# A change to a kernel

A Trainium2 kernel in raw Bass. Each change is traced through the code before it is run; then its result is given, and at the end why.

## The inputs

From the reference program:

~~~python
D_MODEL = 2048
BATCH = 1
SEQ = 256
DEPTH = 2
N_MEM = 256
HEAD_DIM = 128
N_MEM_HEADS = 4
MEM_W = N_MEM_HEADS * HEAD_DIM
MIX_W = D_MODEL - MEM_W
DN_HEADS = MIX_W // HEAD_DIM
DN_CHUNK = 64
CONV_W = 5
GM_GROUPS = MIX_W // HEAD_DIM
GM_CHUNK = 128
FFN_HIDDEN = 4 * D_MODEL
N_MIXERS = 2
N_DN_LAYERS = (DEPTH + 1) // 2
N_GM_LAYERS = DEPTH // 2
DN_IN = 4 * MIX_W + 4 * DN_HEADS + MEM_W
GM_IN = 2 * MIX_W + MEM_W
RMS_EPS = 1e-6
L2_EPS = 1e-6
kernel_name = "bidir_hybrid_deltanet_gmlp_memxattn"
_drawn_inputs = setup_inputs
def setup_inputs(seed: int = 0) -> dict:
    key = jax.random.key(seed)
    ks = jax.random.split(key, 24)
    f32 = jnp.float32
    nrm = lambda k, shape, scale: jax.random.normal(k, shape, f32) * scale
    gain = lambda k, shape: 1.0 + 0.05 * jax.random.normal(k, shape, f32)
    dt = jnp.exp(jax.random.uniform(ks[5], (N_DN_LAYERS, 2, DN_HEADS), f32)
                 * (np.log(0.1) - np.log(0.001)) + np.log(0.001))
    return {
        "x": nrm(ks[0], (BATCH, SEQ, D_MODEL), 1.0),
        "mem": nrm(ks[1], (BATCH, N_MEM, D_MODEL), 1.0),
        "mem_norm_g": gain(ks[2], (D_MODEL,)),
        "tok_norm_g": gain(ks[3], (DEPTH, D_MODEL)),
        "dn_w_in": nrm(ks[4], (N_DN_LAYERS, D_MODEL, DN_IN), D_MODEL ** -0.5),
        "dn_conv_w": nrm(ks[6], (N_DN_LAYERS, CONV_W, 3 * MIX_W), CONV_W ** -0.5),
        "dn_a_log": jnp.log(jax.random.uniform(ks[7], (N_DN_LAYERS, 2, DN_HEADS), f32, 1.0, 16.0)),
        "dn_dt_bias": dt + jnp.log(-jnp.expm1(-dt)),
        "dn_out_norm_g": gain(ks[8], (N_DN_LAYERS, HEAD_DIM)),
        "gm_w_in": nrm(ks[9], (N_GM_LAYERS, D_MODEL, GM_IN), D_MODEL ** -0.5),
        "gm_v_norm_g": gain(ks[10], (N_GM_LAYERS, MIX_W)),
        "gm_w_s": nrm(ks[11], (N_GM_LAYERS, GM_GROUPS, GM_CHUNK, GM_CHUNK), 0.5 * GM_CHUNK ** -0.5),
        "gm_b_s": gain(ks[12], (N_GM_LAYERS, GM_GROUPS, GM_CHUNK)),
        "mem_w_kv": nrm(ks[13], (DEPTH, D_MODEL, 2 * MEM_W), D_MODEL ** -0.5),
        "tok_w_out": nrm(ks[14], (DEPTH, MIX_W + MEM_W, D_MODEL), (MIX_W + MEM_W) ** -0.5),
        "ffn_norm_g": gain(ks[15], (DEPTH, D_MODEL)),
        "ffn_w1": nrm(ks[16], (DEPTH, D_MODEL, FFN_HIDDEN), D_MODEL ** -0.5),
        "ffn_w2": nrm(ks[17], (DEPTH, FFN_HIDDEN, D_MODEL), FFN_HIDDEN ** -0.5),
        "final_norm_g": gain(ks[18], (D_MODEL,)),
    }
def setup_inputs(seed=0):
    import zlib
    import numpy as np
    out = dict(_drawn_inputs(seed))
    spreads = {}
    factors = {'mem_norm_g': 8.0, 'gm_v_norm_g': 21.964, 'gm_b_s': 11.13, 'dn_out_norm_g': 3.748}
    for name, (base, spread) in spreads.items():
        noise = np.random.default_rng([zlib.crc32(name.encode()), seed]).standard_normal(out[name].shape)
        drawn = base * np.exp(spread * noise) if base else spread * noise
        out[name] = __import__('jax').numpy.asarray(drawn.astype(out[name].dtype))
    for name, factor in factors.items():
        out[name] = (out[name] * factor).astype(out[name].dtype)
    return out
~~~

## The kernel

This version passes the check below. Parts that the changes do not touch are left out, as marked.

~~~python
from contextlib import ExitStack
from itertools import chain
import numpy as np
import concourse.bass as bass
from concourse import mybir
F32 = mybir.dt.float32
F32R = mybir.dt.float32r
ACT = mybir.ActivationFunctionType
ALU = mybir.AluOpType
AX = mybir.AxisListType
P = 128
D = 2048
SEQ = 256
HD = 128
NH = 12
MIX = NH * HD
# ... lines 17 to 22 left out
SLOTS = 8
EPS = 1e-6
LEVELS = (2, 4, 8, 16, 32, 64)
# ... lines 26 to 32 stand in the diff
    i = np.arange(P)
    upper = i[:, None] <= i[None, :]
    c = np.zeros((P, C_ALL), np.float32)
    c[:, C_ID:C_ID + P] = np.eye(P)
    c[:, C_UP:C_UP + P] = upper
    c[:, C_LO:C_LO + P] = upper.T
    c[:, C_BIGF:C_BIGF + P] = np.where(upper, 0.0, BIG)
    c[:, C_BIGB:C_BIGB + P] = np.where(upper.T, 0.0, BIG)
    first = (i[:, None] % 2 == 1) & (i[None, :] == i[:, None] - 1)
    c[:, C_M1L:C_M1L + P] = -first.astype(np.float32)
    c[:, C_M1T:C_M1T + P] = -first.T.astype(np.float32)
    c[:, C_ONE:C_ONE + P] = 1.0
    j = np.arange(HALF)
# ... lines 46 to 51 stand in the diff
R_FFN = (27, 62)
R_GM = 51
B_QM, B_DN, B_GM = 2, 3, 53
B_DN1 = B_DN + 3
B_Z2 = B_DN1 + 10
LATE = ("z", "e0", "e1", "q", "k", "v")
B_OUT = (17, 60)
# ... lines 59 to 65 stand in the diff
DV = DI + 6 * (V_LEVEL + 1)
DQ = DI + 6 * (Q_LEVEL + 1) + 2
DFT = DI + 6 * len(LEVELS) + 4
# ... lines 69 to 71 left out
A_KT1 = A_DN + 2 * DN_AUX
A_DN2 = A_KT1 + 4
DMA0, DMA2 = DF, DI
# ... lines 75 to 80 left out
A_WS = A_TN1 + 8
# ... lines 82 to 85 left out
A_RS = (A_RS0, A_FN1 + 8)
# ... lines 87 to 99 left out
def encoder_trunk(nc, x, mem, x_columns, mem_columns, mem_gain_columns, consts, tok_norm_g, dn_w_in, dn_conv_w, dn_a_log, dn_dt_bias,
                  dn_out_norm_g, gm_w_in, gm_v_norm_g, gm_w_s, gm_b_s, mem_w_kv, tok_w_out, ffn_norm_g,
                  ffn_w1, ffn_w2, final_norm_g, out):
    ctx = ExitStack()
    sem_of = {}
    def sem(name):
        if name not in sem_of:
            sem_of[name] = ctx.enter_context(nc.semaphore(name))
        return sem_of[name]
    def sb(stack, name, shape, dt=F32):
        return stack.enter_context(nc.sbuf_tensor(name, shape, dt))
    with ctx:
        cst = sb(ctx, "cst", [P, C_ALL])
        dn = ExitStack()
# ... lines 114 to 119 stand in the diff
        pairY = sb(dn, "pairY", [P, 2, 4, P])
        gall = sb(dn, "gall", [P, 2 * G_ROWS, NH])
        gs = sb(dn, "gs", [P, 2 * G_ROWS, 4])
        gx = sb(dn, "gx", [P, 96])
# ... lines 124 to 126 left out
        ss = sb(dn, "ss", [P, 3, 2, 4])
        rs = sb(dn, "rs", [P, 3, 2, 4])
        before = ExitStack()
# ... lines 130 to 135 stand in the diff
        late = ExitStack()
        xn_late = sb(late, "xn_late", [P, 2, D])
        relu = sb(late, "relu", [P, 2, 2, NB])
        mixers = ExitStack()
        q_mem = sb(mixers, "q_mem", [P, 2, NB])
        q_memT = sb(mixers, "q_memT", [P, 4, SEQ])
        vg = sb(mixers, "vg", [P, 2, MIX])
        ug = sb(mixers, "ug", [P, 2, MIX])
        ws = sb(mixers, "ws", [P, NH, P])
        wsT = sb(mixers, "wsT", [P, NH, P])
        vgain = sb(mixers, "vgain", [P, MIX])
        mixers.close()
        hid_hi = sb(late, "hid_hi", [P, 32, SEQ], F32R)
# ... lines 149 to 155 left out
        raw = sb(ctx, "raw", [P, SLOTS, NB])
        xT = sb(ctx, "xT", [P, KT, 2, SEQ], F32R)
        xT_hi, xT_lo = xT[:, :, 0], xT[:, :, 1]
        over_h = ExitStack()
        late_mem = sb(over_h, "late_mem", [P, 2, 8, SEQ], F32R)
        over_h.close()
        h = sb(ctx, "h", [P, 2, D])
        memKT = sb(ctx, "memKT", [P, 2, 4, SEQ])
        memV = sb(ctx, "memV", [P, 2, 2, NB])
        mix = sb(ctx, "mix", [P, 2, MIX])
        gains = sb(ctx, "gains", [P, N_SMALL])
        conv_w = sb(ctx, "conv_w", [P, 180])
        stat = sb(ctx, "stat", [P, 2, 2])
# ... lines 169 to 182 stand in the diff
        conv_rows = tok[0:90, 1, 0, 0:256].rearrange("p (a c) -> p a c", a=2)
        wg = kqT[:].rearrange("p a h t -> p (a h t)")[:, 0:KT * 48].rearrange("p (k n) -> p k n", n=48)
        ktok = Y[:].rearrange("p d (m h) i -> p d m (h i)", m=2)
        proj = projections[:, 0:3 * 2 * NB].rearrange("p (x m c) -> p x m c", x=3, m=2)
        padded = SEQ + CONV - 1
        qk_pad = r1[:, 0:8 * padded].rearrange("p (x c t) -> p x c t", x=2, c=4)
        qk_conv = r1[:, 8 * padded:8 * padded + 8 * SEQ].rearrange("p (x c t) -> p x c t", x=2, c=4)
# ... lines 190 to 192 left out
        NT = r1[:, 0:2048].rearrange("p (d m h i) -> p d m h i", d=2, m=2, h=4)
        XL = r1[:, 2048:4096].rearrange("p (d m h i) -> p d m h i", d=2, m=2, h=4)
        XoddT = r1[:, 4096:5120].rearrange("p (d c i) -> p d c i", d=2, c=4)
        XT0 = r1[:, 5120:6144].rearrange("p (m h i) -> p m h i", m=2, h=4)
        Xodd = r1[:, 5120:6144].rearrange("p (d x j) -> p d x j", d=2, x=8)
        Wmat = [XT0, XL[:, 1]]
# ... lines 199 to 206 stand in the diff
        kdec = [by_head(tok[:, 1, d]) for d in range(2)]
        v_tok = [by_head(tok[:, 2, m]) for m in range(2)]
        mem_cols = r1[:, 0:4096].rearrange("p (k t) -> p k t", k=KT)
        x_cols = h[:].rearrange("p m (k t) -> p (m k) t", k=KT // 2)
        early_rows = [attnT[:].rearrange("p a b h i -> p (a b h i)"), state_out[:].rearrange("p a b n -> p (a b n)")]
# ... lines 212 to 216 left out
        up_T = relu[:].rearrange("p j m (f t) -> p j (m f) t", f=2)
# ... lines 218 to 224 left out
        ident = cst[:, C_ID:C_ID + P]
        ones = cst[:, C_ONE:C_ONE + P]
# ... lines 227 to 239 left out
        def filled(e, n, rounds=0):
            e.wait_ge(aux_filled[n % 4], rounds + (n // 4 + 1))
        def drained(e, n, rounds=0):
            e.wait_ge(aux_drained[n % 4], rounds + (n // 4 + 2))
# ... lines 244 to 256 left out
        def freed(ins, n):
            return ins.then_inc(aux_drained[n % 4], 1)
# ... lines 259 to 274 left out
        def _(sp):
# ... lines 276 to 306 left out
            def load_rows(src, name, piece):
                m, half = piece // 2, piece % 2
                cols = slice(half * (D // 2), (half + 1) * (D // 2))
                sp.dma_start(early_rows[m][:, cols], src[0, m * P:(m + 1) * P, cols]).then_inc(sem(f"{name}{m}"), 16)
# ... lines 311 to 322 left out
            for s in range(SLABS):
                load_mem_pair(s)
                load(mem_w_kv[0], 0, 0, 0, s)
                if s == 3:
                    sp.dma_start(cst[:, 0:P], consts[:, 0:P]).then_inc(sem("identity_loaded"), 16)
# ... lines 328 to 340 left out
            sp.dma_start(cst[:, P:], consts[:, P:]).then_inc(sem("consts_loaded"), 16)
# ... lines 342 to 389 left out
            sp.dma_start(vgain[:], gm_v_norm_g[0:1].broadcast_to([P, MIX])).then_inc(sem("vgain_loaded"), 16)
# ... lines 391 to 395 left out
            sp.dma_start(final_gain, final_norm_g.rearrange("(a d) -> a d", a=1)
                         .broadcast_to([P, D])).then_inc(sem("final_gain_loaded"), 16)
# ... lines 398 to 405 left out
        def _(pe):
# ... lines 407 to 446 left out
            def first_up(layer):
                for s in range(SLABS):
                    drained(pe, ffn_fill[layer][s])
# ... lines 450 to 453 left out
            def transposes(n, pieces, rounds=0):
                may_fill(pe, n, rounds)
                for col, src in pieces:
                    w = src.shape[0]
                    t = pe.transpose(aux[n % 4][0:src.shape[1], col:col + w], src, cst[0:w, C_ID:C_ID + w])
                t.then_inc(aux_filled[n % 4], 1)
# ... lines 460 to 462 left out
            def block_steps(B, R, fill=None):
                for s in range(SLABS):
                    if fill is not None:
                        drained(pe, fill[s])
# ... lines 467 to 507 left out
            def gates():
# ... lines 509 to 515 left out
                drained(pe, n)
# ... lines 517 to 520 left out
                n = A_GATE + 2
# ... lines 522 to 524 left out
                b = aux[n % 4]
                for m in range(2):
                    row = 2 * (G_G + m)
                    for d, c in ((0, C_UP), (1, C_LO)):
                        pe.matmul(b[:, m * 24 + d * 12:m * 24 + d * 12 + 12], cst[:, c:c + P],
                                  gall[:, row + d, :], start=True, stop=True)
# ... lines 531 to 536 stand in the diff
                    pe.wait_ge(result_drained[m], R + 3)
                for hp in range(2):
                    pair_transposes(n0 + hp, q, hp)
                yield
                for m in range(2):
                    for hp in range(2):
                        n = n0 + 2 + 2 * m + hp
                        drained(pe, n0 + hp)
                        may_fill(pe, n)
                        for k in range(2):
                            mm = pe.matmul(aux[n % 4][:, k * 256:(k + 1) * 256], qT[:, 2 * hp + k, m * P:(m + 1) * P],
# ... lines 548 to 556 left out
                for hp in range(2):
                    n = n0 + 10 + hp
                    drained(pe, n0 + 6 + 2 * hp)
                    drained(pe, n0 + 7 + 2 * hp)
# ... lines 561 to 568 left out
            def deltanet(g, base, rnd, roomy=False):
                at = lambda n: base + n + (0 if roomy else last_shift(n))
                bank = lambda n: aux[at(n) % 4]
                fill = lambda n: may_fill(pe, at(n), rnd)
                have = lambda n: drained(pe, at(n), rnd)
                done = lambda mm, n: mm.then_inc(aux_filled[at(n) % 4], 1)
# ... lines 575 to 584 left out
                def by_tokens(X, n0):
                    src = kqT[:, X] if X < 2 else conv[X]
# ... lines 587 to 599 left out
                yield
                mix_pairs(0, 1)
                yield
# ... lines 603 to 609 stand in the diff
                for m in range(2):
                    for hp in range(2):
                        n = DG + 2 * m + hp
                        fill(n)
                        for k in range(2):
                            hh = 2 * hp + k
                            mm = pe.matmul(bank(n)[:, k * 256:(k + 1) * 256], kqT[:, 1, hh, m * P:(m + 1) * P],
                                           kqT[:, 0:2, hh, m * P:(m + 1) * P], start=True, stop=True)
                        done(mm, n)
# ... lines 619 to 622 left out
                for m in range(2):
                    have(DG + 2 * m)
                    have(DG + 2 * m + 1)
                    for d in range(2):
                        transposes(at(DH + 2 * m + d), [(k * P, NT[:, d, m, k, :]) for k in range(4)], rnd)
# ... lines 628 to 631 left out
                for l, s in enumerate(LEVELS):
                    even = lambda c, d: XL[:, d, c // 2, 2 * (c % 2):2 * (c % 2) + 2, :].rearrange(
                        "p h (b two s) -> p h b two s", two=2, s=s)[:, :, :, 0, :]
                    for d in range(2):
                        pe.wait_ge(sem("odd_rows_ready"), g * 2 * len(LEVELS) + (2 * l + d + 1))
                        if l == 0:
# ... lines 638 to 644 stand in the diff
                    for d in range(2):
                        pe.wait_ge(sem("odd_columns_ready"), g * 2 * len(LEVELS) + (2 * l + d + 1))
                        transposes(at(level_aux(l, d, "XT")),
                                   [(c * P, two_of(Xodd, d, c)) for c in range(4)], rnd)
                    yield
                    for d in range(2):
                        have(level_aux(l, d, "Y"))
                        have(level_aux(l, d, "XT"))
# ... lines 653 to 724 left out
            def projection_part(part, t, R):
                for n in range(4):
                    for j, p in enumerate(part):
                        if p < 6:
                            drained(pe, mix_fill[0][p])
# ... lines 730 to 742 left out
            def ffn(layer, next_steps, next_fill=None):
                for half in range(2):
# ... lines 745 to 751 left out
                    if half == 0:
                        for n in range(4):
                            drained(pe, A_RS[layer] - n)
# ... lines 755 to 795 left out
            def mixing():
# ... lines 797 to 801 left out
                for q in range(3):
                    drained(pe, A_WS + q)
# ... lines 804 to 821 left out
            def out_block(n):
                for s in range(SLABS):
                    if s < 6:
                        drained(pe, mix_fill[1][s])
# ... lines 826 to 841 left out
        def _(act):
# ... lines 843 to 847 left out
            def head(B):
# ... lines 849 to 878 left out
            def copy_aux(n, dst, src):
                filled(act, n)
                freed(act.activation(dst, src, ACT.Copy), n)
# ... lines 882 to 906 left out
            def memory_result(b):
                dst = ktok[:, b // 2, 0, :] if b % 2 == 0 else memV[:, b // 2, 0, :]
# ... lines 909 to 915 left out
            def early_steps():
                for step in range(3 * SLABS):
# ... lines 918 to 924 left out
                    if step == SMALL_STEP + 1:
                        n = A_SMALL
                        filled(act, n)
                        act.activation(gains[:, KT:], aux[n % 4][:, 0:N_SMALL - KT], ACT.Copy).then_inc(sem("other_gains"), 1)
# ... lines 929 to 946 left out
            def gates():
# ... lines 948 to 959 left out
                act.activation(gall[:, 2 * G_EGC:2 * G_EGC + 4, :].rearrange("p r h -> p (r h)"),
                               gx[:, 0:48], ACT.Exp).then_inc(sem("gate_exps"), 1)
                act.activation(gall[:, 2 * G_EKD:2 * G_EKD + 4, :].rearrange("p r h -> p (r h)"),
                               gtmp[:, 0].rearrange("p m c -> p (m c)"), ACT.Exp).then_inc(sem("gate_exps"), 1)
                yield
            def attention(layer, n0):
                qT, prob, probT = (buffers[layer][k] for k in ("qT", "prob", "probT"))
                for hp in range(2):
                    copy_aux(n0 + hp, qT[:, 2 * hp:2 * hp + 2, :], src=pair(n0 + hp))
                yield
                for j in range(4):
                    n = n0 + 2 + j
                    act.wait_ge(sem("score_max"), 8 * layer + 2 * (j + 1))
                    for k in range(2):
                        c = 2 * j + k
                        e = act.activation(prob[:, j // 2, 2 * (j % 2) + k, :], aux[n % 4][:, k * SEQ:(k + 1) * SEQ],
# ... lines 976 to 978 left out
                        else:
                            freed(e, n)
# ... lines 981 to 990 left out
            def deltanet(g, base, rnd, roomy=False):
                at = lambda n: base + n + (0 if roomy else last_shift(n))
                fil = lambda n: filled(act, at(n), rnd)
                bank = lambda n: aux[at(n) % 4]
                halves = lambda n: bank(n)[:].rearrange("p (k t) -> p k t", k=2)
                free = lambda ins, n: freed(ins, at(n))
# ... lines 997 to 1044 left out
                for f in range(4):
                    drained(act, at(DF + f), rnd)
                    act.activation(NT[:, f // 2, f % 2], NT[:, f // 2, f % 2], ACT.Exp).then_inc(sem("decay_ready"), 1)
# ... lines 1048 to 1053 left out
                def odd_rows(s):
                    for d in range(2):
                        act.activation(NTodd[:, d].rearrange("p x (b s) -> p x b s", s=s),
                                       NT[:, d].rearrange("p m h (b two s) -> p (m h) b two s", two=2, s=s)[:, :, :, 1, :],
                                       ACT.Copy).then_inc(sem("odd_rows_ready"), 1)
# ... lines 1059 to 1065 stand in the diff
                    drained(act, at(DG + 2 * m + 1), rnd)
                    drained(act, at(DH + 2 * m + 1), rnd)
                odd_rows(LEVELS[0])
# ... lines 1069 to 1071 left out
                for l, s in enumerate(LEVELS):
                    for d in range(2):
                        if l > 0:
                            drained(act, at(level_aux(l - 1, d, "XY")), rnd)
# ... lines 1076 to 1082 stand in the diff
                    for d in range(2):
                        n = level_aux(l, d, "XT")
                        fil(n)
                        free(act.activation(XoddT[:, d].rearrange("p c i -> p (c i)"), bank(n)[:], ACT.Copy), n)
                    if l + 1 < len(LEVELS):
                        odd_rows(LEVELS[l + 1])
# ... lines 1089 to 1108 left out
                for d in range(2):
                    drained(act, at(DO2 + d), rnd)
# ... lines 1111 to 1156 left out
            def first_up(layer):
                for t in range(SLABS):
                    split(B_FFN[layer] + (t + 2) // 8, (t + 2) % 8)
                    if t == SLABS - 3:
                        norm_known(act, (N_FFN0, N_FFN1)[layer])
                        for m in range(2):
# ... lines 1163 to 1169 stand in the diff
                act.wait_ge(sem("hidden_split"), n + 1)
                result(act, B)
                for f in range(4):
                    act.activation(up_T[:, j, f, :], up_bank(R_FFN[layer], j, f)[:, 0:SEQ], ACT.Copy
# ... lines 1174 to 1176 left out
            def hidden(layer, half, it, j):
                act.wait_ge(sem("squared"), half * 8 + it * 2 + (16 * layer + j + 1))
                act.activation(hid_hi[:, bass.ds(it * 8 + 4 * j, 4), :], up_T[:, j], ACT.Copy).then_inc(sem("hidden_hi"), 1)
# ... lines 1180 to 1214 left out
            def block_squares(i, tokens=range(2)):
                for m in tokens:
# ... lines 1217 to 1219 left out
                    act.activation(relu[:, i % 2, m], h[:, m, i * NB:(i + 1) * NB], ACT.Square, scale=D ** -0.5,
                                   accum_out=parts[:, m, i:i + 1]).then_inc(sem("block_squares"), 1)
            def values(b):
                def drain():
                    dst, i = (vg, b) if b < 3 else (ug, b - 4)
# ... lines 1225 to 1231 left out
            def mixing():
# ... lines 1233 to 1235 left out
                for q in range(3):
                    copy_aux(A_WS + q, wsT[:, 4 * q:4 * q + 4, :],
                             src=aux[(A_WS + q) % 4][:].rearrange("p (k t) -> p k t", k=4))
# ... lines 1239 to 1270 left out
        def _(dve):
# ... lines 1272 to 1283 left out
            def head(B):
# ... lines 1285 to 1302 left out
            def sum_squares(src, junk, m, k=0):
                dve.tensor_tensor_reduce(out=junk, in0=src, in1=src, scale=1.0, scalar=0.0, op0=ALU.mult,
                                         op1=ALU.add, accum_out=stat[:, k, m:m + 1]).then_inc(sem(f"squares_summed{m}"), 1)
# ... lines 1306 to 1321 left out
            def over(v, n):
                return v.unsqueeze(1).broadcast_to([P, n, v.shape[1]])
# ... lines 1324 to 1343 left out
            def memory_result(b):
                dst = ktok[:, b // 2, 1, :] if b % 2 == 0 else memV[:, b // 2, 1, :]
                return lambda: copy_result(b, b % 2, 1, dst, N_MEM)
            def early_steps():
                for step in range(3 * SLABS):
# ... lines 1349 to 1361 left out
                    if step == GATE_SPLIT_STEP:
                        dve.wait_ge(sem("gate_hi"), 1)
                        dve.tensor_tensor(wg_lo[:], wg, wg_hi[:].bitcast(F32), ALU.subtract).then_inc(sem("gate_weights_split"), 1)
# ... lines 1365 to 1367 left out
            def gates():
# ... lines 1369 to 1371 left out
                dve.tensor_copy(gate_T[0:96, :], aux[n % 4][0:96, 0:SEQ]).then_inc(sem("gate_half"), 1)
# ... lines 1373 to 1388 left out
                drained(dve, n)
                dve.wait_ge(sem("gate_rows_loaded"), 32)
                dve.tensor_tensor(gtmp[:, 0], gt[:, :, 0:24], over(rows24[:, 1], 2), ALU.add).then_inc(steps, 1)
                dve.wait_ge(steps, 1)
                dve.tensor_scalar(gtmp[:, 1], gtmp[:, 0], -1.0, None, ALU.mult).then_inc(steps, 1)
# ... lines 1394 to 1399 left out
                dve.tensor_tensor(gtmp[:, 0], gtmp[:, 0], gtmp[:, 4], ALU.add).then_inc(steps, 1)
                dve.wait_ge(steps, 5)
                dve.tensor_tensor(gtmp[:, 0], gtmp[:, 0], over(rows24[:, 0], 2), ALU.mult).then_inc(steps, 1)
                dve.wait_ge(steps, 6)
                gm = lambda a: gall[:, 2 * a:2 * a + 4, :].rearrange("p (m d) h -> p m (d h)", m=2)
                dve.tensor_scalar(gm(G_G), gtmp[:, 0], -1.0, None, ALU.mult).then_inc(steps, 1)
                dve.tensor_scalar(gtmp[:, 3], gtmp[:, 3], 1.0, None, ALU.add).then_inc(steps, 1)
# ... lines 1407 to 1410 left out
                n = A_GATE + 2
                filled(dve, n)
                freed(dve.tensor_copy(gx[:], aux[n % 4][:, 0:96]), n)
                drained(dve, n)
                dve.tensor_copy(gm(G_GC), gx[:, 0:48].rearrange("p (m c) -> p m c", m=2)).then_inc(steps, 1)
                dve.tensor_tensor(gtmp[:, 0].rearrange("p m c -> p (m c)"), gx[:, 48:96], gx[:, 0:48], ALU.subtract
                                  ).then_inc(steps, 1)
# ... lines 1418 to 1423 stand in the diff
                yield
                for j in range(4):
                    n = n0 + 2 + j
                    filled(dve, n)
                    dve.tensor_reduce(amax[:, 2 * j:2 * j + 2], aux[n % 4][:].rearrange("p (k t) -> p k t", k=2),
                                      AX.X, ALU.max).then_inc(sem("score_max"), 1)
                    dve.wait_ge(sem("score_max"), 8 * layer + 2 * j + 1)
                    dve.tensor_scalar(nmax[:, 2 * j:2 * j + 2], amax[:, 2 * j:2 * j + 2], -(HD ** -0.5), None, ALU.mult
# ... lines 1432 to 1434 left out
                for j in range(4):
                    drained(dve, n0 + 2 + j)
# ... lines 1437 to 1446 left out
            def deltanet(g, base, rnd, roomy=False):
                at = lambda n: base + n + (0 if roomy else last_shift(n))
                fil = lambda n: filled(dve, at(n), rnd)
                have = lambda n: drained(dve, at(n), rnd)
                bank = lambda n: aux[at(n) % 4]
                heads = lambda n: by_head(bank(n)[:])
                free = lambda ins, n: freed(ins, at(n))
# ... lines 1454 to 1464 left out
                def convolve(X, *steps):
                    for i in steps:
# ... lines 1467 to 1470 left out
                        for c in range(4):
# ... lines 1472 to 1474 left out
                            dve.scalar_tensor_tensor(out=conv[X][:, c], in0=xpad[X][:, c, tap:tap + SEQ], scalar=w,
                                                     in1=conv[X][:, c], op0=ALU.mult, op1=ALU.add).then_inc(taps, 1)
                def means():
                    dve.wait_ge(sem("head_squares1"), g * 8 + 8)
                    dve.tensor_scalar(ss[:, 1], ss[:, 1], 1.0, EPS, ALU.mult, ALU.add).then_inc(sem("head_means"), 1)
# ... lines 1480 to 1521 left out
                mix_pairs(0, 1)
                yield
# ... lines 1524 to 1531 stand in the diff
                for m in range(2):
                    for hp in range(2):
                        n = DG + 2 * m + hp
                        fil(n)
                        view = bank(n)[:].rearrange("p (k two i) -> p k two i", k=2, two=2)
                        for d in range(2):
                            dve.tensor_tensor(attnT[:, d, m, 2 * hp:2 * hp + 2, :], view[:, :, 0, :],
                                              NT[:, d, m, 2 * hp:2 * hp + 2, :], ALU.mult).then_inc(sem("attn_ready"), 1)
                        dve.wait_ge(sem("attn_ready"), g * 8 + (2 * (2 * m + hp) + 2))
                        for d in range(2):
                            for k in range(2):
                                hh = 2 * hp + k
                                e = dve.scalar_tensor_tensor(out=NT[:, d, m, hh, :], in0=view[:, k, 1, :],
                                                             scalar=beta(m, d, hh), in1=NT[:, d, m, hh, :],
                                                             op0=ALU.mult, op1=ALU.mult)
# ... lines 1547 to 1552 stand in the diff
                for _ in range(1 * roomy):
                    yield
                for m in range(2):
                    n = DH + 2 * m
                    fil(n)
                    free(dve.tensor_tensor(XL[:, 0, m], heads(n), over(cst[:, C_M1L:C_M1L + P], 4), ALU.mult), n)
                    have(n)
                    dve.tensor_tensor(XL[:, 0, m], XL[:, 0, m], over(ident, 4), ALU.add).then_inc(sem("x0_vector"), 1)
# ... lines 1561 to 1563 left out
                for l, s in enumerate(LEVELS):
# ... lines 1565 to 1608 left out
                for n, kind in ((DKS, G_NEG), (DQS, G_EGC)):
                    for d in range(2):
# ... lines 1611 to 1614 left out
                        dst = v_tok[m] if n == DKS else by_head(o[:, m])
# ... lines 1616 to 1637 left out
                for m in range(2):
                    om = by_head(o[:, m])
                    dve.tensor_tensor(om, om, rows(rs[:, 2, m], P), ALU.mult).then_inc(sem("out_normed"), 1)
                for m in range(2):
                    dve.wait_ge(result_drained[m], g * 6 + (R_DN + 6))
                for m in range(2):
                    dve.wait_ge(sem("out_normed"), g * 2 + (m + 1))
                    t = mix[:, m, bass.ds(g * NB, NB)]
                    dve.tensor_tensor(t, o[:, m], t, ALU.mult).then_inc(sem("mixed"), 1)
# ... lines 1647 to 1651 left out
            def heads_stream():
                for t in range(8 * B_DN, 8 * B_DN1):
                    split((t + 2) // 8, (t + 2) % 8)
                    X = t // 8 - B_DN
# ... lines 1656 to 1658 left out
            def late_stream(g):
                for t in range(40):
# ... lines 1661 to 1669 left out
                    if t in (27, 31):
                        r = R_DN + 6 + t // 28
                        dve.wait_ge(tile_used, g * 80 + (16 * B_DN1 + 2 * t + 2))
                        for m in range(2):
                            dst = late_sums[t // 28][:, m]
# ... lines 1675 to 1697 left out
            def relu_result(layer, n, R, j):
                drained(dve, A_RS[layer])
                for f in range(4):
                    dve.wait_ge(sem("up_high"), 4 * n + (f + 1))
                    e = dve.tensor_tensor(up_T[:, j, f, :], up_T[:, j, f, :], up_bank(R_FFN[layer], j, f)[:, SEQ:], ALU.add)
# ... lines 1703 to 1705 left out
                        e.then_inc(sem("up_aux_free"), 1)
                if j == 0:
                    for m in range(2):
# ... lines 1709 to 1715 stand in the diff
                         block_steps(B_FFN[0], lambda: relu_result(0, 0, R_FFN[0], 0))))
            def add_result(B, parity, i):
                result(dve, B)
                for m in range(2):
                    t = h[:, m, bass.ds(i * NB, NB)]
                    free_result(dve.tensor_tensor(t, t, banks[2 * parity + m][:], ALU.add), m)
            def hidden(layer, half, it, j):
                dve.wait_ge(sem("hidden_hi"), half * 8 + it * 2 + (16 * layer + j + 1))
                t = bass.ds(it * 8 + 4 * j, 4)
                dve.tensor_tensor(hid_lo[:, t, :], up_T[:, j], hid_hi[:, t, :].bitcast(F32), ALU.subtract
# ... lines 1726 to 1736 left out
            def final_scale(m):
                dve.wait_ge(sem("eps_added"), 1)
                dve.wait_ge(sem("block_squares"), 7 + m)
                dve.tensor_reduce(stat[:, 0, m:m + 1], parts[:, m], AX.X, ALU.add).then_inc(sem("final_sums"), 1)
                dve.wait_ge(sem("gained"), 7 + m)
                dve.wait_ge(sem("final_rstd"), m + 1)
                for n in (2, 3):
                    t = xn_late[:, m, n * NB:(n + 1) * NB]
                    dve.tensor_scalar(t, t, rstd[:, 0, m:m + 1], None, ALU.mult).then_inc(sem(f"output_ready{m}{n}"), 1)
# ... lines 1746 to 1790 left out
            def mixing():
# ... lines 1792 to 1795 left out
                for m in range(2):
                    dve.scalar_tensor_tensor(out=vg[:, m], in0=vg[:, m], scalar=rstd[:, 1, m:m + 1], in1=vgain[:],
                                             op0=ALU.mult, op1=ALU.mult).then_inc(sem("v_normalised"), 1)
# ... lines 1799 to 1807 left out
            def gate(b):
                for m in range(2):
                    dve.wait_ge(result_drained[m], R_GM + 4 + b + 3)
                for m in range(2):
                    if b == 0:
                        for q in range(3):
                            drained(dve, A_SG + 3 * m + q)
                    t = mix[:, m, b * NB:(b + 1) * NB]
                    dve.tensor_tensor(t, t, ug[:, m, b * NB:(b + 1) * NB], ALU.mult).then_inc(sem("gated"), 1)
# ... lines 1817 to 1845 left out
        def _(pool):
            def inverse_root(dst, src, width, mult, eps, name, first):
                pool.tensor_scalar(dst, src, mult, eps, ALU.mult, ALU.add).then_inc(sem(name), 1)
                pool.wait_ge(sem(name), first + 1)
                pool.tensor_tensor(dst, dst, neg_half[:, 0:width], ALU.pow).then_inc(sem(name), 1)
# ... lines 1851 to 1855 left out
            pool.memset(zeros[:], 0.0).then_inc(sem("filled_constants"), 1)
            pool.memset(parts[:, :, 4:5], EPS).then_inc(sem("eps_added"), 1)
# ... lines 1858 to 1860 left out
            for sums in (memV[:, 1], memKT[:, 1]):
                pool.memset(sums, 0.0).then_inc(sem("late_sums_cleared"), 1)
# ... lines 1863 to 1866 left out
            pool.wait_ge(sem("gate_exps"), 6)
            for hp in range(2):
                drained(pool, A_ATT0 + 10 + hp)
# ... lines 1870 to 1879 stand in the diff
                have = lambda n: drained(pool, at(n), rnd)
                flat = lambda t: t.rearrange("p m h -> p (m h)")
                for c in (0, 2 + SEQ):
                    pool.memset(qk_pad[:, :, :, c:c + 2], 0.0).then_inc(sem("padded"), 1)
                pool.tensor_copy(gs[:], gall[:, :, bass.ds(g * 4, 4)]).then_inc(sem("group_gates"), 1)
                have(DA + 5)
# ... lines 1886 to 1906 stand in the diff
                    spread_gates(g + 1)
# ... lines 1908 to 1913 stand in the diff
            deltanet(2, A_DN2, 0)
            def square_hidden(layer, half, it, j):
                pool.wait_ge(sem("activated"), half * 8 + it * 2 + (16 * layer + j + 1))
                t = relu[:, j].rearrange("p m n -> p (m n)")
                pool.tensor_tensor(t, t, t, ALU.mult).then_inc(sem("squared"), 1)
# ... lines 1919 to 1956 left out
~~~

## The check

Each version is built for the chip and then run in the instruction-level simulator with its race detector on. The run must end, and the outputs must be finite and agree with the reference within bounds. A version can fail by a data race, a semaphore race, a deadlock, NaN or inf, wrong values, a read of memory that it has not written, or a refusal by the build. The simulator fills memory that was never written with NaN and refuses most reads of bytes that still belong to an earlier tile.

## Change 1, to the kernel above

~~~diff
--- before.py
+++ after.py
@@ -26,7 +26,9 @@
 HALF = P // 2
 BIG = 1e30
 C_ID, C_UP, C_LO, C_BIGF, C_BIGB, C_M1L, C_M1T, C_ONE, C_LEV = (0, 128, 256, 384, 512, 640, 768, 896, 1024)
-C_ALL = C_LEV + len(LEVELS) * HALF
+C_STAT, C_MOVE, C_HEAD = (C_LEV + len(LEVELS) * HALF + n for n in (0, 2, 4))
+C_ALL = C_HEAD + NH
+GATE_K = 56
 G_G, G_GC, G_EGC, G_EKD, G_BETA, G_NEG = 0, 2, 4, 6, 8, 10
 G_ROWS = 12
 def shape_constants():
@@ -46,6 +48,11 @@
     for n, s in enumerate(LEVELS):
         ok = (i[:, None] % HALF) // s == j[None, :] // s
         c[:, C_LEV + n * HALF:C_LEV + (n + 1) * HALF] = ok
+    spread, own = i < 2 * NH, (i >= 32) & (i < 32 + 2 * NH)
+    c[:, C_STAT], c[:, C_STAT + 1] = -own.astype(np.float32), spread
+    c[:, C_MOVE], c[:, C_MOVE + 1] = spread, own
+    head = np.where(spread, i, i - 32) % NH
+    c[:, C_HEAD:C_HEAD + NH] = (head[:, None] == np.arange(NH)) & (spread | own)[:, None]
     return c
 R_KV, R_QM, R_DN = 0, 2, 3
 R_OUT = (19, 58)
@@ -59,7 +66,7 @@
 B_FFN = (21, 64)
 PART_A = (0, 1, 6, 7, 2, 3)
 PART_B = (4, 5)
-A_SMALL, A_KT, A_GATE, A_ATT0, A_DN = 0, 1, 5, 8, 20
+A_SMALL, A_KT, A_GATE, A_ATT0, A_DN = 0, 1, 5, 9, 21
 ORDER = (1, 0, 2)
 DA, DD, DF, DG, DH, DI = 0, 6, 8, 12, 16, 20
 V_LEVEL, Q_LEVEL = 2, 4
@@ -114,6 +121,9 @@
         r1 = sb(dn, "r1", [P, 6192])
         tok = sb(dn, "tok", [P, 3, 2, NB])
         kqT = sb(dn, "kqT", [P, 2, 4, SEQ])
+        over_Y = ExitStack()
+        g_up = sb(over_Y, "g_up", [GATE_K, 4, 4, P], F32R)
+        over_Y.close()
         Y = sb(dn, "Y", [P, 2, 8, P])
         attnT = sb(dn, "attnT", [P, 2, 2, 4, P])
         state_out = sb(dn, "state_out", [P, 2, 2, NB])
@@ -130,6 +140,7 @@
         wg_both = sb(before, "wg_both", [P, KT, 96], F32R)
         wg_hi, wg_lo = wg_both[:, :, 0:48], wg_both[:, :, 48:96]
         gate_T = sb(before, "gate_T", [P, SEQ])
+        gate_parts = sb(before, "gate_parts", [P, 4, GATE_K], F32R)
         before.close()
         projections = sb(dn, "projections", [P, 3 * 2 * NB + 16])
         dn.close()
@@ -169,14 +180,16 @@
         rstd = sb(ctx, "rstd", [P, 2, 2])
         parts = sb(ctx, "parts", [P, 2, 5])
         neg_half = sb(ctx, "neg_half", [P, 8])
+        gate_stat = sb(ctx, "gate_stat", [GATE_K, 4, P], F32R)
         pos_half = sb(ctx, "pos_half", [P, 8])
         amax = sb(ctx, "amax", [P, 8])
         nmax = sb(ctx, "nmax", [P, 8])
         asum = sb(ctx, "asum", [P, 8])
         arec = sb(ctx, "arec", [P, 8])
         zeros = sb(ctx, "zeros", [P, HALF])
-        rstd_diag = sb(ctx, "rstd_diag", [P, 2, P])
-        rstd_row = sb(ctx, "rstd_row", [P, SEQ])
+        rstd_both = sb(ctx, "rstd_both", [P, 4, P])
+        rstd_diag, rstd_row = rstd_both[:, 0:2], rstd_both[:, 2:4].rearrange("p a t -> p (a t)")
+        gate_move = rstd_both[0:GATE_K]
         banks = [ctx.enter_context(nc.psum_tensor(f"pair{i}", [P, NB], F32)) for i in range(4)]
         aux = [ctx.enter_context(nc.psum_tensor(f"aux{i}", [P, NB], F32)) for i in range(4)]
         small_rows = tok[0:N_SMALL - KT, 0, 0, 0:P]
@@ -199,8 +212,6 @@
         S = state_out[:, 0].rearrange("p d (h i) -> p d h i", h=4)
         o = state_out[:, 1]
         NTodd = Y[:, 0].rearrange("p (d x) i -> p d (x i)", d=2).rearrange("p d (x i) -> p d x i", x=8)
-        g_up = Y[:].rearrange("p d (b h) i -> p (d b) h i", b=2)
-        g_big = state_out[:].rearrange("p a b (h i) -> p (a b) h i", h=4)
         sq = attnT[:].rearrange("p a b h i -> p (a b) h i")
         by_head = lambda t: t.rearrange("p (h i) -> p h i", h=4)
         v_new = [by_head(tok[:, 0, d]) for d in range(2)]
@@ -531,6 +542,10 @@
                     mm = pe.matmul(b[:, 48 + m * 24:72 + m * 24], ones, gall[:, row:row + 2, :], start=True, stop=True)
                 mm.then_inc(aux_filled[n % 4], 1)
                 yield
+                yield
+                pe.wait_ge(sem("gate_parts"), 4)
+                transposes(A_GATE + 3, [(f * P, gate_parts[:, f].bitcast(F32)) for f in range(4)])
+                yield
             def attention(layer, n0, R):
                 q, qT, prob, probT = (buffers[layer][k] for k in ("q", "qT", "prob", "probT"))
                 for m in range(2):
@@ -603,7 +618,7 @@
                 for f in range(4):
                     fill(DF + f)
                     pe.wait_ge(sem("gates_spread"), g * 4 + (f + 1))
-                    done(pe.matmul(bank(DF + f)[:], ones, g_up[:, f].rearrange("p h i -> p (h i)"),
+                    done(pe.matmul(bank(DF + f)[:], gate_stat[:, 2 * (f % 2) + f // 2], g_up[:, f].rearrange("p h i -> p (h i)"),
                                    start=True, stop=True), DF + f)
                 yield
                 pe.wait_ge(sem("silu_done"), g * 3 + 2)
@@ -638,7 +653,7 @@
                             if d == 0:
                                 pe.wait_ge(sem("x0_vector"), g * 2 + 2)
                             else:
-                                pe.wait_ge(sem("x0_pool"), g * 4 + 4)
+                                pe.wait_ge(sem("x0_back"), g * 4 + 4)
                         else:
                             have(level_aux(l - 1, d, "XY"))
                         product(level_aux(l, d, "Y"), lambda c: two_of(NTodd, d, c), lambda c: even(c, d), P, 4)
@@ -1059,7 +1074,7 @@
                 for m in range(2):
                     n = DH + 2 * m + 1
                     fil(n)
-                    act.wait_ge(sem("x0_pool"), g * 4 + (2 * m + 1))
+                    act.wait_ge(sem("x0_back"), g * 4 + (2 * m + 1))
                     free(act.activation(NT[:, 1, m].rearrange("p h i -> p (h i)"), bank(n)[:], ACT.Copy), n)
                 for m in range(2):
                     drained(act, at(DG + 2 * m), rnd)
@@ -1076,7 +1091,7 @@
                         elif d == 0:
                             act.wait_ge(sem("x0_vector"), g * 2 + 2)
                         else:
-                            act.wait_ge(sem("x0_pool"), g * 4 + 4)
+                            act.wait_ge(sem("x0_back"), g * 4 + 4)
                         act.activation(Xodd[:, d].rearrange("p x (b s) -> p x b s", s=s),
                                        XL[:, d].rearrange("p m h (b two s) -> p (m h) b two s", two=2, s=s)[:, :, :, 1, :],
                                        ACT.Copy).then_inc(sem("odd_columns_ready"), 1)
@@ -1163,7 +1178,7 @@
                             act.activation(rstd_diag[:, m], ident, ACT.Copy, scale=rstd[:, 0, m:m + 1]
                                            ).then_inc(sem("rstd_diagonal"), 1)
                     if t == SLABS - 1:
-                        copy_aux(A_RS[layer], rstd_row[:], src=aux[A_RS[layer] % 4][:, 0:SEQ])
+                        copy_aux(A_RS[layer], rstd_row, src=aux[A_RS[layer] % 4][:, 0:SEQ])
                         up_highs(layer, B_FFN[layer], 16 * layer, 0)
                     yield
             def up_highs(layer, B, n, j):
@@ -1418,6 +1433,23 @@
                 dve.tensor_copy(gtmp[:, 1].rearrange("p m c -> p (m c)"), gx[:, 0:48]).then_inc(steps, 1)
                 dve.wait_ge(sem("gate_exps"), 5)
                 dve.tensor_scalar(gm(G_NEG), gm(G_EGC), -1.0, None, ALU.mult).then_inc(steps, 1)
+                parts = sem("gate_parts")
+                sums = gx[:, 0:48].rearrange("p (f h) -> p f h", h=NH)
+                dve.tensor_copy(gate_parts[:, :, 24:32], zeros[:, 0:32].rearrange("p (f h) -> p f h", h=8)).then_inc(parts, 1)
+                dve.tensor_copy(gate_parts[:, :, 0:NH], sums).then_inc(parts, 1)
+                dve.wait_ge(parts, 2)
+                dve.tensor_tensor(gate_parts[:, :, NH:24], sums, gate_parts[:, :, 0:NH].bitcast(F32), ALU.subtract).then_inc(parts, 1)
+                dve.wait_ge(parts, 3)
+                dve.tensor_copy(gate_parts[:, :, 32:GATE_K], gate_parts[:, :, 0:24].bitcast(F32)).then_inc(parts, 1)
+                yield
+                yield
+                n = A_GATE + 3
+                filled(dve, n)
+                rows_of = aux[n % 4][0:GATE_K, :].rearrange("p (f i) -> p f i", f=4)
+                scalars = lambda c: (cst[0:GATE_K, c:c + 1], cst[0:GATE_K, c + 1:c + 2])
+                dve.tensor_scalar(gate_stat[:], rows_of, *scalars(C_STAT), ALU.mult, ALU.add).then_inc(sem("gate_stat"), 1)
+                dve.wait_ge(sem("gate_stat"), 1)
+                freed(dve.tensor_scalar(gate_move, rows_of, *scalars(C_MOVE), ALU.mult, ALU.add), n)
                 yield
             def attention(layer, n0):
                 prob = buffers[layer]["prob"]
@@ -1524,8 +1556,8 @@
                 means()
                 for f in range(4):
                     fil(DF + f)
-                    dve.wait_ge(sem("gates_masked"), g * 4 + (f + 1))
-                    free(dve.tensor_tensor(NT[:, f // 2, f % 2], heads(DF + f), g_big[:, f], ALU.subtract), DF + f)
+                    c = (C_BIGF, C_BIGB)[f // 2]
+                    free(dve.tensor_tensor(NT[:, f // 2, f % 2], heads(DF + f), over(cst[:, c:c + P], 4), ALU.subtract), DF + f)
                 yield
                 dve.wait_ge(sem("decay_ready"), g * 4 + 4)
                 dve.wait_ge(sem("betas_scaled"), g + 1)
@@ -1547,6 +1579,12 @@
                                 if (d, k) != (1, 1):
                                     e.then_inc(sem("n_part"), 1)
                         free(e, n)
+                    have(DG + 2 * m)
+                    have(DG + 2 * m + 1)
+                    dst = XL[:, 1, m]
+                    dve.tensor_tensor(dst, NT[:, 1, m], over(cst[:, C_M1L:C_M1L + P], 4), ALU.mult).then_inc(sem("x0_back"), 1)
+                    dve.wait_ge(sem("x0_back"), g * 4 + (2 * m + 1))
+                    dve.tensor_tensor(dst, dst, over(ident, 4), ALU.add).then_inc(sem("x0_back"), 1)
                     if m == 1:
                         attention_part()
                     yield
@@ -1709,7 +1747,7 @@
                         dve.wait_ge(result_drained[m], R + 4)
                 else:
                     dve.wait_ge(sem("up_aux_free"), 2 * n + 6)
-                dve.scalar_tensor_tensor(out=up_T[:, j], in0=up_T[:, j], scalar=0.0, in1=over(rstd_row[:], 4),
+                dve.scalar_tensor_tensor(out=up_T[:, j], in0=up_T[:, j], scalar=0.0, in1=over(rstd_row, 4),
                                          op0=ALU.max, op1=ALU.mult).then_inc(sem("activated"), 1)
             beside(refill(ffn_fill[0], GN_FFN, REFILL_OUT, 48, R_FFN[0]),
                    chain(out_part(PART_B, 8 * B_OUT[0] + 24, R_OUT[0] + 4),
@@ -1870,10 +1908,10 @@
             heads = lambda v: v.unsqueeze(2).broadcast_to([P, 4, P])
             over = lambda v: v.unsqueeze(1).broadcast_to([P, 4, P])
             def spread_gates(g):
+                chosen = cst[0:GATE_K, C_HEAD + 4 * g:C_HEAD + 4 * g + 4].unsqueeze(2).broadcast_to([GATE_K, 4, P])
                 for f in range(4):
                     d, m = f // 2, f % 2
-                    c = (C_UP, C_LO)[d]
-                    pool.tensor_tensor(g_up[:, f], over(cst[:, c:c + P]), heads(gall[:, 2 * (G_G + m) + d, g * 4:g * 4 + 4]), ALU.mult
+                    pool.tensor_tensor(g_up[:, f], gate_move[:, 2 * m + d].unsqueeze(1).broadcast_to([GATE_K, 4, P]), chosen, ALU.mult
                                        ).then_inc(sem("gates_spread"), 1)
             def deltanet(g, base, rnd, roomy=False):
                 at = lambda n: base + n + (0 if roomy else last_shift(n))
@@ -1886,21 +1924,8 @@
                 z = zeros[:, 0:2].unsqueeze(1).broadcast_to([P, 4, 2])
                 for c in (0, 2 + SEQ):
                     pool.tensor_tensor(v_pad[:, :, c:c + 2], z, z, ALU.add).then_inc(sem("v_padded"), 1)
-                pool.wait_ge(sem("head_squares1"), g * 8 + 4)
-                for f in range(4):
-                    d, m = f // 2, f % 2
-                    c = (C_BIGF, C_BIGB)[d]
-                    pool.tensor_tensor(g_big[:, f], over(cst[:, c:c + P]), heads(gall[:, 2 * (G_GC + m) + d, g * 4:g * 4 + 4]), ALU.add
-                                       ).then_inc(sem("gates_masked"), 1)
                 pool.wait_ge(sem("head_means"), g + 1)
                 pool.tensor_tensor(flat(rs[:, 1]), flat(ss[:, 1]), pos_half[:], ALU.pow).then_inc(sem("head_root"), 1)
-                for m in range(2):
-                    have(DG + 2 * m)
-                    have(DG + 2 * m + 1)
-                    dst = XL[:, 1, m]
-                    pool.tensor_tensor(dst, NT[:, 1, m], over(cst[:, C_M1L:C_M1L + P]), ALU.mult).then_inc(sem("x0_pool"), 1)
-                    pool.wait_ge(sem("x0_pool"), g * 4 + (2 * m + 1))
-                    pool.tensor_tensor(dst, dst, over(ident), ALU.add).then_inc(sem("x0_pool"), 1)
                 if g < 2:
                     for d in range(2):
                         have(level_aux(len(LEVELS) - 1, d, "Y"))
@@ -1908,6 +1933,7 @@
                 pool.wait_ge(sem("out_means"), g + 1)
                 pool.tensor_tensor(flat(rs[:, 2]), flat(ss[:, 2]), neg_half[:], ALU.pow).then_inc(sem("out_rstd"), 1)
                 pool.wait_ge(sem("mixed"), g * 2 + 2)
+            drained(pool, A_GATE + 3)
             spread_gates(0)
             for g in range(2):
                 deltanet(g, A_DN + g * DN_AUX, 0, True)
~~~

### Trace

1. The diff, hunk by hunk.
- Constants: C_STAT=1408, C_MOVE=1410, C_HEAD=1412, C_ALL=1424, GATE_K=56, with five new column groups in `consts`.
- A_ATT0 goes 8→9 and A_DN 20→21.
- g_up becomes its own F32R tensor [56,4,4,128] over Y. gate_parts [P,4,56] joins `before`. gate_stat is new in ctx. rstd_diag, rstd_row and gate_move become views of rstd_both. The old g_up and g_big views go.
- PE: a transpose fill at A_GATE+3, a K=56 decay matmul, and x0_pool renamed x0_back.
- ACT: the rename, and `rstd_row` without `[:]`.
- DVE: hi/lo parts, gate_stat and gate_move, a mask subtract straight from cst, and the XL[:,1] start.
- Pool: g_up from gate_move; the g_big and XL work removed; a wait on A_GATE+3.

2. Is the algebra the same? `-own, spread` gives gate_stat rows 0..23 = 0·v+1 = 1, rows 24..31 = 0, rows 32..55 = -v. `spread, own` gives gate_move rows 0..23 = v, 24..31 = 0, 32..55 = 1. C_HEAD selects row i%12 (or (i-32)%12) for its head. The matmul at output row j, column (h,i) is gc[i,h] (hi+lo) minus gc[j,h] (hi+lo). The DVE then subtracts C_BIGF or C_BIGB. The old form was gc[i] − (BIG + gc[j]), so they agree.

3. Do the indices agree? PE writes column m*24+d*12, so `"p (f h) -> p f h", h=NH` gives f=2m+d. For spread index f=2d+m the pool reads `gate_move[:, 2 * m + d]`. PE reads `gate_stat[:, 2 * (f % 2) + f // 2]`, which is 2m+d. f=1 (d=0, m=1) takes 2 in both; f=2 takes 1 in both; f=3 takes 3.

4. Is F32R precise enough? hi is rounded on the copy and lo is sums minus hi, then rounded. Both survive the fp32 transpose, and a later F32R write leaves an already rounded value. Every product has a factor of 1 or ±value, so the loss is that of lo's rounding. Masked entries go to about −1e30 and exp gives 0.

5. Is every byte of gate_parts written before the transposes? Columns 24:32 come from zeros, 0:12 is hi, and `wait_ge(parts, 2)` stands before 12:24. `wait_ge(parts, 3)` stands before the copy of 0:24 into 32:56. The fourth increment meets `pe.wait_ge(sem("gate_parts"), 4)`. All 56 columns are covered, so the zero rows 24..31 come out as zeros, not NaN. `zeros` is filled by Pool's memset at its start. gx is read after `drained(dve, n)`.

6. Are the transposes legal? src is [128,56], out is aux[0][0:56, f*128:(f+1)*128], four pieces in one 2 KiB bank. Both tensor_scalar reads take one PSUM input and two fp32 [56,1] SBUF scalars. Rows 0:56 of the bank are all written first.

7. Does C_STAT arrive before the DVE reads it? `consts[:, P:]` is loaded under consts_loaded. PE's matmul with C_UP at A_GATE+2 needs those same bytes, and the DVE waits `filled(dve, n)` on that fill and then on A_GATE+3. The order is transitive, and Pool inherits it through `drained(pool, A_GATE + 3)`.

8. The drain count: A_GATE+3=8 is bank 0, and the wait is aux_drained[0] ≥ 8//4+2 = 4. One `freed` follows the second tensor_scalar. The first, gate_stat, is covered by `wait_ge(sem("gate_stat"), 1)` before it. Fill 12 (A_ATT0+3) may start only after that drain. The numbers stay contiguous: 5,6,7,8, then 9..20, then 21. Fills derive their banks with `n % 4`, so the shift of one carries through the printed code, and the FFN wait `A_RS[layer] - n` for n=0..3 still covers all four banks.

9. Does gate_parts collide with projections? Preceding it are wg_both (1536 floats) and gate_T (256), so if nothing in the left-out lines lies below, it covers floats 1792..2016 of projections, inside x=1, m=1. A projection result comes from PE matmuls of a later block. If PE issues that block after the gate transposes, its completion follows theirs, because the Trainium skill states that matmuls complete in program order. The calls that order the blocks are left out.

10. Does gate_move get overwritten while still needed? It is rstd_both[0:56]. The last reader is spread_gates(2), called in the g=1 trip of Pool. The printed writer of rstd_diag is ACT's first_up after `norm_known`; that norm needs h after the output blocks, which need `mixed` from group 2, whose DF matmuls wait gates_spread 12. That closes it.

11. Is g_up over Y safe? g_up is 2048 floats, exactly Y's. Pool keeps its waits: A_ATT0+10+hp for ktok at the start, and the last-level `have` calls before spread_gates(g+1). K=56 means partitions 56..127 of Y are never read as g_up. Both matmul operands start at partition 0 and are F32R.

12. The moved XL[:,1] start. Last element of NT[:,1,m]: e at (d,k)=(1,1) carries `free(e, n)`, and `have(DG + 2 * m)` and `have(DG + 2 * m + 1)` wait for both banks before the multiply, so the same-engine read-after-write is fenced by a semaphore. x0_back goes 1,2 for m=0 and 3,4 for m=1; in g=1 it goes 5..8. ACT waits g*4+2m+1 before overwriting NT[:,1,m], PE and ACT wait g*4+4. A single engine increments it. XL lies over qk_conv, whose data reached kqT before PE's DG matmul, on whose fill the DVE has already waited.

13. Removed Pool work. gates_masked loses its incrementer and its only printed waiter together. The DVE's `means()` still waits `head_squares1` at g*8+8, stricter than the dropped Pool wait at +4. g_big no longer writes state_out, so hazards there only shrink. x0_pool has no printed waiter left.

14. Can the extra steps deadlock? PE gains two yields in gates, the DVE two, ACT none. PE waits gate_parts, which needs gate_exps 5 from ACT, and those need only earlier gate fills. The DVE waits A_GATE+3 two steps after posting parts. ACT may reach attention's `copy_aux(n0 + hp, ...)` up to two steps early relative to PE. The printed split calls run two slabs ahead (`t + 2`), which absorbs a small lead; the interleaving calls for this phase are left out.

15. Space: gate_stat adds 2048 bytes per partition and cst 64; rstd_both equals the two old tiles. The total cannot be formed from the printed lines.

16. Name checks: `parts = sem("gate_parts")` shadows the tile only inside DVE gates, which shows no use of the tile. `rstd_row` is now a 2-D view, and both printed uses dropped `[:]`.

17. Weighing: no printed line yields a fault. The riskiest new access is gate_move inside rstd_both, closed by first_up depending on group 2's `mixed`. Remaining doubt is the unequal step counts and the unseen SBUF total. The forecast is a pass.

Verdict before the run: it passes the check (chance of passing: 76 in 100).

### Result

The version deadlocked.

~~~text
DeadlockException: Deadlock detected!
simulate(): machine quiescent with 41 timeline(s) still parked — deadlock:
  core 0 I-14760: parked on SemWait { wait: SyncWait { sync_type: semaphore, id: 189, ant_name: Some("score_max"), wait_mode: sem_ge_imm, wait_value: Some(2), wait_reg: None }, receive_overhead_ns: 8 }
  core 0 I-18323: parked on SemWait { wait: SyncWait { sync_type: semaphore, id: 108, ant_name: Some("hi_ready"), wait_mode: sem_ge_imm, wait_value: Some(67), wait_reg: None }, receive_overhead_ns: 7 }
  core 0 I-22836: parked on SemWait { wait: SyncWait { sync_type: semaphore, id: 120, ant_name: Some("aux_drained3"), wait_mode: sem_ge_imm, wait_value: Some(6), wait_reg: None }, receive_overhead_ns: 8 }
[cut]
~~~

## Trying a fix

ACT is parked on `score_max` ≥ 2, its j = 0 wait in `attention`; the DVE posts that count in its own j = 0 step. Pool is parked on `aux_drained3` ≥ 6, which is fill 19 = `A_ATT0 + 10`, late in the same attention. The waiter on `hi_ready` ≥ 67 is likely the DVE's (or PE's) tile work, which needs a high half that ACT splits only in a later step; the rest of the message is cut. Change 1 gave `gates` two more yields on PE and on the DVE, none on ACT. ACT therefore reaches the softmax two steps too early, ahead of splits that the DVE needs first. Step 14 saw the lead and wrongly held it absorbed. ACT needs the same two steps, after its last gate exponential, where nothing that `gate_parts` needs is delayed.

~~~diff
--- before.py
+++ after.py
@@ -978,4 +978,6 @@
                                gtmp[:, 0].rearrange("p m c -> p (m c)"), ACT.Exp).then_inc(sem("gate_exps"), 1)
                 yield
+                yield
+                yield
             def attention(layer, n0):
                 qT, prob, probT = (buffers[layer][k] for k in ("qT", "prob", "probT"))
~~~

With two extra yields ACT again enters `attention` at its former distance from PE and the DVE, so the splits that precede the softmax are issued before ACT waits on `score_max`. No semaphore count, fill number or tile size changes. The remaining risk is that the whole chain now ends two steps later beside the projection blocks, or that the deadlock hid a race over `gate_parts`. Both rest partly on left-out lines, so a pass is likely but not certain. Chance of passing: 77 in 100.

The patched version passed the check.

The pass bears out that ACT's lead is the cause: two `yield`s on ACT alone end the deadlock, with no count, fill or tile changed. The patch cures the fault, for the simulator; the patched version was not run on a chip. It adds no wait and keeps the whole change, giving up only ACT's early entry into `attention`. That the waiter on `hi_ready` is tile work whose high half ACT splits later remains a guess at left-out lines.

## Why change 1 failed

The code's step order decides, with the Trainium skill's statement in its PSUM page that ScalarE and VectorE queues are strict FIFO: an instruction queued behind a parked one cannot pass it. Pool's wait is a consequence. A chip would hang too (not run). In the printed lines, nothing but the engines' relative step positions keeps ACT's `score_max` wait behind the work that the DVE needs from ACT first. Change 1 shifted those positions by adding two steps to `gates` on PE and DVE alone. The calls that interleave the steps are left out.

The trace in hindsight. Step 14 stood at the right place and closed it wrongly. It counted "PE gains two yields in gates, the DVE two, ACT none", then let the split calls that "run two slabs ahead (`t + 2`)" absorb the lead. That look-ahead appears in printed streams of both ACT and DVE, so it gives neither any slack over the other, and it was not shown to belong to this phase.

The step also tested only `copy_aux(n0 + hp, ...)`, which waits on PE. It never followed ACT one step further to the `score_max` wait, whose increments stand in DVE's `attention` behind the added `yield`s. Writing the step lists side by side would have shown that DVE now queues this work two steps later than before, while ACT waits for it at its old step. Step 17 then called the unequal counts a remaining doubt instead of following them.

To carry over. When a change adds `yield`s to interleaved per-engine step generators, count them on every engine that shares the phase and follow the next cross-engine waits of an engine that gained fewer than the others, since its in-order queue also holds back work the others need.
